# Per-half storage for the gate maximum and sum in the PEER choice phase on the Vector engine

A Trainium2 kernel in raw Bass, reviewed for correctness before it was run.

## The reference

~~~python
import jax, jax.numpy as jnp
from jax import lax
import numpy as np
D_MODEL = 1024
BATCH = 1
SEQ = 256
DEPTH = 2
GRID_W = 64
CTX_LEN = 256
N_MIXERS = 4
ALPHA = (2 * DEPTH) ** 0.25
BETA = (8 * DEPTH) ** -0.25
LN_EPS = 1e-5
RMS_EPS = 1e-6
NEG_INF = -1e30
ROPE_THETA = 10000.0
Q_BLOCK = 128
F32 = jnp.float32
HGRN_HEADS = 8
HGRN_DK = D_MODEL // HGRN_HEADS
HGRN_DV = D_MODEL // HGRN_HEADS
GLA_CHUNK = 64
SWA_Q_HEADS = 16
SWA_KV_HEADS = 4
SWA_HEAD_DIM = D_MODEL // SWA_Q_HEADS
SWA_WINDOW = 128
NA_HEADS = 16
NA_HEAD_DIM = D_MODEL // NA_HEADS
NA_WIN_ROWS = 8
NA_WIN_COLS = 16
GQA_Q_HEADS = 8
GQA_KV_HEADS = 2
GQA_HEAD_DIM = D_MODEL // GQA_Q_HEADS
PEER_HEADS = 8
PEER_NKEYS = 128
PEER_N = PEER_NKEYS * PEER_NKEYS
PEER_DQ = 256
PEER_TOPK = 16
PEER_CHUNK = 128
kernel_name = 'hybrid_diffusion_hgrn2_swa_natten_gqa_peer'
def layer_norm(x, g, b):
    xf = x.astype(F32)
    mu = jnp.mean(xf, axis=-1, keepdims=True)
    var = jnp.mean(jnp.square(xf - mu), axis=-1, keepdims=True)
    return ((xf - mu) * lax.rsqrt(var + LN_EPS) * g + b).astype(x.dtype)
def rms_norm(x, g):
    xf = x.astype(F32)
    return (xf * lax.rsqrt(jnp.mean(jnp.square(xf), axis=-1, keepdims=True) + RMS_EPS) * g).astype(x.dtype)
def axial_rope(x):
    n_tok, dh = x.shape[1], x.shape[-1]
    t = jnp.arange(n_tok)
    pos = jnp.stack([t // GRID_W, t % GRID_W]).astype(F32)
    d_axis = dh // 2
    inv = ROPE_THETA ** (-jnp.arange(0, d_axis, 2, dtype=F32) / d_axis)
    ang = pos[:, :, None] * inv
    cos = jnp.cos(ang)[:, :, None, :].astype(x.dtype)
    sin = jnp.sin(ang)[:, :, None, :].astype(x.dtype)
    parts = []
    for a, xa in enumerate(jnp.split(x, 2, axis=-1)):
        x1, x2 = jnp.split(xa, 2, axis=-1)
        parts.append(jnp.concatenate([x1 * cos[a] - x2 * sin[a], x2 * cos[a] + x1 * sin[a]], axis=-1))
    return jnp.concatenate(parts, axis=-1)
def qkv_heads(h, w_in, hq, hkv, dh):
    z = h @ w_in
    bsz, n_tok, _ = z.shape
    q = z[..., :hq * dh].reshape(bsz, n_tok, hq, dh)
    k = z[..., hq * dh:(hq + hkv) * dh].reshape(bsz, n_tok, hkv, dh)
    v = z[..., (hq + hkv) * dh:].reshape(bsz, n_tok, hkv, dh)
    return q, k, v
def attend(q, k, v, bias=None, sink=None):
    bsz, lq, hq, dh = q.shape
    hkv = k.shape[2]
    grp = hq // hkv
    s = jnp.einsum('bqhgd,bkhd->bhgqk', q.reshape(bsz, lq, hkv, grp, dh), k).astype(F32) * (dh ** -0.5)
    if bias is not None:
        s = s + bias
    if sink is None:
        p = jax.nn.softmax(s, axis=-1)
    else:
        sk = jnp.broadcast_to(sink.astype(F32).reshape(1, hkv, grp, 1, 1), s.shape[:-1] + (1,))
        p = jax.nn.softmax(jnp.concatenate([s, sk], axis=-1), axis=-1)[..., :-1]
    o = jnp.einsum('bhgqk,bkhd->bqhgd', p.astype(v.dtype), v)
    return o.reshape(bsz, lq, hq, dh)
def unblock(o):
    nb, bsz, blk, h, dh = o.shape
    return o.transpose(1, 0, 2, 3, 4).reshape(bsz, nb * blk, h * dh)
def gla_chunkwise(q, k, v, logf, s0):
    bsz, h, n_tok, _ = q.shape
    n_chunks = n_tok // GLA_CHUNK
    tri = jnp.tril(jnp.ones((GLA_CHUNK, GLA_CHUNK), bool))
    def chunks(a):
        return a.reshape(bsz, h, n_chunks, GLA_CHUNK, a.shape[-1]).transpose(2, 0, 1, 3, 4)
    def step(state, inp):
        qb, kb, vb, gb = inp
        b = jnp.cumsum(gb, axis=2)
        rel = jnp.where(tri[:, :, None], b[:, :, :, None, :] - b[:, :, None, :, :], -jnp.inf)
        att = jnp.einsum('bhtk,bhsk,bhtsk->bhts', qb, kb, jnp.exp(rel))
        o = jnp.einsum('bhts,bhsv->bhtv', att, vb) + jnp.einsum('bhtk,bhkv->bhtv', qb * jnp.exp(b), state)
        b_end = b[:, :, -1:, :]
        state = jnp.exp(b_end[:, :, 0, :, None]) * state + jnp.einsum('bhsk,bhsv->bhkv', kb * jnp.exp(b_end - b), vb)
        return state, o
    state, o = lax.scan(step, s0, (chunks(q), chunks(k), chunks(v), chunks(logf)))
    return o.transpose(1, 2, 0, 3, 4).reshape(bsz, h, n_tok, -1), state
def hgrn2_mixer(hx, hc, w_in, lb, norm_g, w_out, with_ctx):
    def gates(h):
        bsz, n_tok, _ = h.shape
        q, i, f_fw, f_bw, g = jnp.split(h @ w_in, 5, axis=-1)
        heads = lambda a: a.reshape(bsz, n_tok, HGRN_HEADS, -1).transpose(0, 2, 1, 3).astype(F32)
        def decay(fz):
            f = lb + (1.0 - lb) * jax.nn.sigmoid(fz.astype(F32))
            return heads(1.0 - f), heads(jnp.log(f))
        return heads(jax.nn.silu(q)), heads(i), decay(f_fw), decay(f_bw), g
    def readout(o, g):
        bsz, _, n_tok, _ = o.shape
        o = rms_norm(o.transpose(0, 2, 1, 3), norm_g).reshape(bsz, n_tok, D_MODEL)
        return (o.astype(g.dtype) * jax.nn.silu(g)) @ w_out
    flip = lambda a: jnp.flip(a, axis=2)
    qc, vc, (kcf, lcf), (kcb, lcb), gc = gates(hc)
    s0 = jnp.zeros((hc.shape[0], HGRN_HEADS, HGRN_DK, HGRN_DV), F32)
    oc_f, sc_f = gla_chunkwise(qc, kcf, vc, lcf, s0)
    oc_b, sc_b = gla_chunkwise(flip(qc), flip(kcb), flip(vc), flip(lcb), s0)
    qx, vx, (kxf, lxf), (kxb, lxb), gx = gates(hx)
    ox_f, _ = gla_chunkwise(qx, kxf, vx, lxf, sc_f)
    ox_b, _ = gla_chunkwise(flip(qx), flip(kxb), flip(vx), flip(lxb), sc_b)
    yx = readout(ox_f + flip(ox_b), gx)
    yc = readout(oc_f + flip(oc_b), gc) if with_ctx else None
    return yx, yc
def swa_mixer(hx, hc, w_in, sink, w_out, with_ctx):
    bsz, s_len, _ = hx.shape
    qx, kx, vx = qkv_heads(hx, w_in, SWA_Q_HEADS, SWA_KV_HEADS, SWA_HEAD_DIM)
    qc, kc, vc = qkv_heads(hc, w_in, SWA_Q_HEADS, SWA_KV_HEADS, SWA_HEAD_DIM)
    qx, kx = axial_rope(qx), axial_rope(kx)
    pad = ((0, 0), (SWA_WINDOW, SWA_WINDOW), (0, 0), (0, 0))
    kp, vp = jnp.pad(kx, pad), jnp.pad(vx, pad)
    span = Q_BLOCK + 2 * SWA_WINDOW
    ctx_bias = jnp.zeros((Q_BLOCK, kc.shape[1]), F32)
    def block(n):
        start = n * Q_BLOCK
        q = lax.dynamic_slice_in_dim(qx, start, Q_BLOCK, axis=1)
        k = lax.dynamic_slice_in_dim(kp, start, span, axis=1)
        v = lax.dynamic_slice_in_dim(vp, start, span, axis=1)
        qpos = start + jnp.arange(Q_BLOCK)
        kpos = start - SWA_WINDOW + jnp.arange(span)
        ok = (jnp.abs(qpos[:, None] - kpos[None, :]) <= SWA_WINDOW) & (kpos[None, :] >= 0) & (kpos[None, :] < s_len)
        bias = jnp.concatenate([jnp.where(ok, 0.0, NEG_INF), ctx_bias], axis=-1)
        return attend(q, jnp.concatenate([k, kc], axis=1), jnp.concatenate([v, vc], axis=1), bias, sink)
    yx = unblock(lax.map(block, jnp.arange(s_len // Q_BLOCK))) @ w_out
    yc = attend(qc, kc, vc, sink=sink).reshape(bsz, hc.shape[1], D_MODEL) @ w_out if with_ctx else None
    return yx, yc
def na_mixer(hx, hc, w_in, rpb, w_out, with_ctx):
    bsz, s_len, _ = hx.shape
    rows = s_len // GRID_W
    wr = min(NA_WIN_ROWS, rows)
    qx, kx, vx = qkv_heads(hx, w_in, NA_HEADS, NA_HEADS, NA_HEAD_DIM)
    qc, kc, vc = qkv_heads(hc, w_in, NA_HEADS, NA_HEADS, NA_HEAD_DIM)
    col = jnp.arange(GRID_W)
    cstart = jnp.clip(col - NA_WIN_COLS // 2, 0, GRID_W - NA_WIN_COLS)
    col_ok = (col[None, :] >= cstart[:, None]) & (col[None, :] < cstart[:, None] + NA_WIN_COLS)
    dcol = jnp.clip(col[None, :] - col[:, None] + NA_WIN_COLS - 1, 0, 2 * NA_WIN_COLS - 2)
    ctx_bias = jnp.zeros((NA_HEADS, GRID_W, kc.shape[1]), F32)
    def row_block(r):
        rstart = jnp.clip(r - wr // 2, 0, rows - wr)
        q = lax.dynamic_slice_in_dim(qx, r * GRID_W, GRID_W, axis=1)
        k = lax.dynamic_slice_in_dim(kx, rstart * GRID_W, wr * GRID_W, axis=1)
        v = lax.dynamic_slice_in_dim(vx, rstart * GRID_W, wr * GRID_W, axis=1)
        drow = rstart + jnp.arange(wr) - r + NA_WIN_ROWS - 1
        rel = rpb[:, drow[None, :, None], dcol[:, None, :]].astype(F32)
        bias = jnp.where(col_ok[:, None, :], rel, NEG_INF).reshape(NA_HEADS, GRID_W, wr * GRID_W)
        bias = jnp.concatenate([bias, ctx_bias], axis=-1)[None, :, None]
        return attend(q, jnp.concatenate([k, kc], axis=1), jnp.concatenate([v, vc], axis=1), bias)
    yx = unblock(lax.map(row_block, jnp.arange(rows))) @ w_out
    yc = attend(qc, kc, vc).reshape(bsz, hc.shape[1], D_MODEL) @ w_out if with_ctx else None
    return yx, yc
def gqa_mixer(hx, hc, w_in, q_norm, k_norm, w_out, with_ctx):
    bsz, s_len, _ = hx.shape
    qx, kx, vx = qkv_heads(hx, w_in, GQA_Q_HEADS, GQA_KV_HEADS, GQA_HEAD_DIM)
    qc, kc, vc = qkv_heads(hc, w_in, GQA_Q_HEADS, GQA_KV_HEADS, GQA_HEAD_DIM)
    qx, kx = axial_rope(rms_norm(qx, q_norm)), axial_rope(rms_norm(kx, k_norm))
    qc, kc = rms_norm(qc, q_norm), rms_norm(kc, k_norm)
    k_all = jnp.concatenate([kx, kc], axis=1)
    v_all = jnp.concatenate([vx, vc], axis=1)
    def block(n):
        return attend(lax.dynamic_slice_in_dim(qx, n * Q_BLOCK, Q_BLOCK, axis=1), k_all, v_all)
    yx = unblock(lax.map(block, jnp.arange(s_len // Q_BLOCK))) @ w_out
    yc = attend(qc, kc, vc).reshape(bsz, hc.shape[1], D_MODEL) @ w_out if with_ctx else None
    return yx, yc
def peer_ffn(tokens, wq, sub_keys, u, v):
    n_tok, d = tokens.shape
    def chunk(h):
        t = h.shape[0]
        q = (h @ wq).reshape(t, PEER_HEADS, 2, PEER_DQ // 2)
        s = jnp.einsum('thpd,hpnd->thpn', q, sub_keys).astype(F32)
        sv, si = lax.top_k(s, PEER_TOPK)
        cand_s = (sv[:, :, 0, :, None] + sv[:, :, 1, None, :]).reshape(t, PEER_HEADS, -1)
        cand_i = (si[:, :, 0, :, None] * PEER_NKEYS + si[:, :, 1, None, :]).reshape(t, PEER_HEADS, -1)
        best_s, best = lax.top_k(cand_s, PEER_TOPK)
        idx = jnp.take_along_axis(cand_i, best, axis=-1)
        gate = jax.nn.softmax(best_s, axis=-1)
        act = jax.nn.gelu(jnp.einsum('td,thkd->thk', h, u[idx]).astype(F32))
        return jnp.einsum('thk,thkd->td', (gate * act).astype(v.dtype), v[idx])
    out = lax.map(chunk, tokens.reshape(n_tok // PEER_CHUNK, PEER_CHUNK, d))
    return out.reshape(n_tok, d)
def setup_inputs(seed: int = 0) -> dict:
    key = jax.random.key(seed)
    ks = iter(jax.random.split(key, 32))
    nrm = lambda shape, scale: jax.random.normal(next(ks), shape, F32) * scale
    occ = [len(range(m, DEPTH, N_MIXERS)) for m in range(N_MIXERS)]
    d = D_MODEL
    out_scale = d ** -0.5 * BETA
    return {
        'x': nrm((BATCH, SEQ, d), 1.0),
        'c': nrm((BATCH, d), 1.0),
        'ctx': nrm((BATCH, CTX_LEN, d), 1.0),
        'c_ctx': nrm((d,), 1.0),
        'mod_w': nrm((DEPTH, d, 6 * d), d ** -0.5),
        'mod_b': nrm((DEPTH, 6 * d), 0.02),
        'ln_g': 1.0 + nrm((DEPTH, 2, d), 0.02),
        'ln_b': nrm((DEPTH, 2, d), 0.02),
        'peer_wq': nrm((DEPTH, d, PEER_HEADS * PEER_DQ), d ** -0.5),
        'peer_keys': nrm((DEPTH, PEER_HEADS, 2, PEER_NKEYS, PEER_DQ // 2), (PEER_DQ // 2) ** -0.5),
        'peer_u': nrm((DEPTH, PEER_N, d), d ** -0.5),
        'peer_v': nrm((DEPTH, PEER_N, d), BETA),
        'hgrn_w_in': nrm((occ[0], d, 5 * d), d ** -0.5),
        'hgrn_lb_logits': nrm((DEPTH + 1, HGRN_HEADS * HGRN_DK), 0.1),
        'hgrn_norm_g': 1.0 + nrm((occ[0], HGRN_DV), 0.02),
        'hgrn_w_out': nrm((occ[0], d, d), out_scale),
        'swa_w_in': nrm((occ[1], d, (SWA_Q_HEADS + 2 * SWA_KV_HEADS) * SWA_HEAD_DIM), d ** -0.5),
        'swa_sink': nrm((occ[1], SWA_Q_HEADS), 0.1),
        'swa_w_out': nrm((occ[1], SWA_Q_HEADS * SWA_HEAD_DIM, d), out_scale),
        'na_w_in': nrm((occ[2], d, 3 * NA_HEADS * NA_HEAD_DIM), d ** -0.5),
        'na_rpb': nrm((occ[2], NA_HEADS, 2 * NA_WIN_ROWS - 1, 2 * NA_WIN_COLS - 1), 0.02),
        'na_w_out': nrm((occ[2], NA_HEADS * NA_HEAD_DIM, d), out_scale),
        'gqa_w_in': nrm((occ[3], d, (GQA_Q_HEADS + 2 * GQA_KV_HEADS) * GQA_HEAD_DIM), d ** -0.5),
        'gqa_q_norm': 1.0 + nrm((occ[3], GQA_HEAD_DIM), 0.02),
        'gqa_k_norm': 1.0 + nrm((occ[3], GQA_HEAD_DIM), 0.02),
        'gqa_w_out': nrm((occ[3], GQA_Q_HEADS * GQA_HEAD_DIM, d), out_scale),
    }
def reference(x, c, ctx, c_ctx, mod_w, mod_b, ln_g, ln_b, peer_wq, peer_keys, peer_u, peer_v,
              hgrn_w_in, hgrn_lb_logits, hgrn_norm_g, hgrn_w_out,
              swa_w_in, swa_sink, swa_w_out,
              na_w_in, na_rpb, na_w_out,
              gqa_w_in, gqa_q_norm, gqa_k_norm, gqa_w_out):
    lower_bounds = jnp.cumsum(jax.nn.softmax(hgrn_lb_logits.astype(F32), axis=0), axis=0)
    cond_x = jax.nn.silu(c)
    cond_c = jax.nn.silu(c_ctx)
    for i in range(DEPTH):
        kind, occ = i % N_MIXERS, i // N_MIXERS
        last = i == DEPTH - 1
        mx = jnp.split((cond_x @ mod_w[i] + mod_b[i])[:, None, :], 6, axis=-1)
        mc = jnp.split(cond_c @ mod_w[i] + mod_b[i], 6, axis=-1)
        hx = x * (1.0 + mx[1]) + mx[0]
        hc = ctx * (1.0 + mc[1]) + mc[0]
        if kind == 0:
            yx, yc = hgrn2_mixer(hx, hc, hgrn_w_in[occ], lower_bounds[i], hgrn_norm_g[occ], hgrn_w_out[occ], not last)
        elif kind == 1:
            yx, yc = swa_mixer(hx, hc, swa_w_in[occ], swa_sink[occ], swa_w_out[occ], not last)
        elif kind == 2:
            yx, yc = na_mixer(hx, hc, na_w_in[occ], na_rpb[occ], na_w_out[occ], not last)
        else:
            yx, yc = gqa_mixer(hx, hc, gqa_w_in[occ], gqa_q_norm[occ], gqa_k_norm[occ], gqa_w_out[occ], not last)
        x = layer_norm(ALPHA * x + mx[2] * yx, ln_g[i, 0], ln_b[i, 0])
        tokens = (x * (1.0 + mx[4]) + mx[3]).reshape(-1, D_MODEL)
        if not last:
            ctx = layer_norm(ALPHA * ctx + mc[2] * yc, ln_g[i, 0], ln_b[i, 0])
            tokens = jnp.concatenate([tokens, (ctx * (1.0 + mc[4]) + mc[3]).reshape(-1, D_MODEL)], axis=0)
        y = peer_ffn(tokens, peer_wq[i], peer_keys[i], peer_u[i], peer_v[i])
        n_lat = x.shape[0] * x.shape[1]
        x = layer_norm(ALPHA * x + mx[5] * y[:n_lat].reshape(x.shape), ln_g[i, 1], ln_b[i, 1])
        if not last:
            ctx = layer_norm(ALPHA * ctx + mc[5] * y[n_lat:].reshape(ctx.shape), ln_g[i, 1], ln_b[i, 1])
    return x
_drawn_inputs = setup_inputs
def setup_inputs(seed=0):
    import zlib
    import numpy as np
    out = dict(_drawn_inputs(seed))
    spreads = {}
    factors = {'hgrn_lb_logits': 7.898, 'hgrn_norm_g': 3.844, 'swa_sink': 64.0}
    for name, (base, spread) in spreads.items():
        noise = np.random.default_rng([zlib.crc32(name.encode()), seed]).standard_normal(out[name].shape)
        drawn = base * np.exp(spread * noise) if base else spread * noise
        out[name] = __import__('jax').numpy.asarray(drawn.astype(out[name].dtype))
    for name, factor in factors.items():
        out[name] = (out[name] * factor).astype(out[name].dtype)
    return out
~~~

## The kernel before

This version failed with a data race:

~~~text
RaceCondition: Single-core race (core 0)
WRITE(arena) without proper synchronization with prior op READ(arena) which is DVE instruction #740, but this WRITE is only synchronized with DVE instructions through #739.
Prior Instruction I-6981 : DVE TensorTensor wait:S[vector_steps]>=374 out=[dt.float32@arena_set+27392:[[32768, 128], [1, 128]]] in=[dt.float32@arena_set+26368:[[32768, 128], [1, 128]], dt.float32@arena_set+27520:[[32768, 128], [1, 8], [0, 16]]] op=AluOpType.mult  update:S[vector_steps]++1
Current Instruction I-6986 : DVE TensorCopy out=[dt.float32@arena_set+27520:[[32768, 128], [1, 8]]] in=[dt.float32@arena_set+26496:[[32768, 128], [16, 8]]]  update:S[vector_steps]++1
~~~

Parts that the change does not touch are left out, as marked.

~~~python
from contextlib import ExitStack
import numpy as np
import concourse.bass as bass
from concourse import mybir
F32 = mybir.dt.float32
F32R = mybir.dt.float32r
U32 = mybir.dt.uint32
U8 = mybir.dt.uint8
ALU = mybir.AluOpType
ACT = mybir.ActivationFunctionType
AX = mybir.AxisListType
P = 128
D = 1024
KT = D // P
SEQ = 256
CTX = 256
TOK = SEQ + CTX
NB = TOK // P
DEPTH = 2
ALPHA = (2 * DEPTH) ** 0.25
LN_EPS = 1e-5
RMS_EPS = 1e-6
HEADS = 8
LEVELS = 8
CHUNKS = 6
WCOLS = 512
MOD_TILES = DEPTH * CHUNKS * D // WCOLS
HCOLS = 5 * P
WSLOT = KT * HCOLS
SWA_Q, SWA_KV, SWA_D = 16, 4, 64
SWA_SCALE = SWA_D ** -0.5
PH = 8
TOPK = 16
ACT_T = 5
NK = 128
PT_ = 256
PASSES = 3
LOWEST = -3.4e38
SCORE_MASK = -1e30
C_ID, C_IOTA, C_ONE, C_ROT, C_COS, C_SIN, C_MASK = 0, 128, 256, 384, 512, 768, 1024
C_KEEP, C_ALL = 384, 1024 + 256
# ... lines 42 to 58 left out
def build(nc, a):
    ctx = ExitStack()
    with ctx:
        def sem(name):
            return ctx.enter_context(nc.semaphore(name))
        def sb(name, shape, dt=F32):
            return ctx.enter_context(nc.sbuf_tensor(name, shape, dt))
        modd = nc.dram_tensor("mod_scratch", [2, DEPTH * CHUNKS * D], F32, kind="Internal").ap()
        xs = nc.dram_tensor("x_scratch", [NB, P, D], F32, kind="Internal").ap()
# ... lines 68 to 84 left out
        banks = [ctx.enter_context(nc.psum_tensor(f"bank{i}", [P, 512], F32)) for i in range(8)]
# ... lines 86 to 96 left out
        W = [0, WSLOT]
        A_HT = 2 * WSLOT
        A_OT = A_HT + 4096
        A_HD = A_OT + 4096
        HD = 6144
        A_KT = A_HD + 2 * HD
        A_ST = A_KT + 768
# ... lines 104 to 109 left out
        A_LN = A_HD + 1024
# ... lines 111 to 130 left out
        setup_v = sem("setup_vector")
        cond_done = sem("cond_done")
        mod_pe = [sem(f"mod_product{i}") for i in range(2)]
        mod_v = [sem(f"mod_biased{i}") for i in range(2)]
        mod_out = sem("mod_stored")
        mod_back = sem("mod_reloaded")
        mod_t = sem("mod_transposed")
        mod_c = sem("mod_columns")
        x_in = sem("x_loaded")
        xT_pe = sem("x_transposed")
        hT_done = sem("hT_ready")
        hT_h = sem("hT_high")
        hT_l = sem("hT_low")
        hw_h = sem("head_weights_high")
        hw_l = sem("head_weights_low")
        proj = sem("head_projected")
        vproj = sem("head_values_projected")
        sig = sem("head_sigmoids")
        vsb = sem("head_values_copied")
        init = sem("head_scaled")
        lvl = sem("level_products")
        lvlcp = sem("level_copied_out")
        upd = sem("level_decays_applied")
        kc_sb = sem("level_keys_ready")
        kt_pe = sem("keys_transposed")
        kt_sb = sem("keys_copied")
        ds = sem("state_products")
        st_done = sem("states_ready")
        o_pe = sem("head_output")
        sq_done = sem("head_squares")
        ss_pe = sem("head_square_sums")
        ms_a = sem("head_mean_squares")
        rms_p = sem("head_scales")
        y_done = sem("head_finished")
        rdiag = sem("head_scale_diagonals")
        rbc = sem("head_scales_spread")
        onorm = sem("head_normalised")
        ln_in = sem("ln_rows_loaded")
        ln_res = sem("ln_residual_loaded")
        y_pe = sem("mixer_output")
        y_used = sem("mixer_output_used")
        ln_v = sem("ln_variances")
        ln_p = sem("ln_scales")
        ln_r = sem("ln_statistics")
        ln_n = sem("ln_normalised")
        ln_o = sem("ln_finished")
        x_out = sem("x_stored")
        x1T = sem("tokens_transposed")
        h1 = sem("tokens_modulated")
        hh = sem("tokens_high_part")
        hl = sem("tokens_low_part")
        keys_in = sem("keys_loaded")
        qw_h = [sem(f"query_weights_high{i}") for i in range(4)]
        qw_l = [sem(f"query_weights_low{i}") for i in range(4)]
        qw_pe = [sem(f"query_products{i}") for i in range(4)]
        pq_sb = sem("queries_copied")
        ps_pe = sem("score_products")
        ps_sb = sem("scores_copied")
        jch = sem("choices_made")
        jon = sem("column_numbers_ready")
        ex_v = sem("gate_shifted")
        ex_a = sem("gate_exponentials")
        ch_t = sem("choices_transposed")
        ch_sb = sem("choices_copied")
        onehot = [sem(f"onehots{i}") for i in range(2)]
        coleq = [sem(f"column_onehots{i}") for i in range(2)]
        colw = [sem(f"columns_weighed{i}") for i in range(2)]
        g_pe = [sem(f"gate_products{i}") for i in range(2)]
        g_sb = [sem(f"gates_stored{i}") for i in range(2)]
        u_in = [sem(f"u_loaded{i}") for i in range(2)]
        v_in = [sem(f"v_loaded{i}") for i in range(2)]
        u_h = [sem(f"u_high{i}") for i in range(2)]
        u_l = [sem(f"u_low{i}") for i in range(2)]
        v_h = [sem(f"v_high{i}") for i in range(2)]
        v_l = [sem(f"v_low{i}") for i in range(2)]
        s_pe = [sem(f"expert_scores{i}") for i in range(2)]
        s_act = [sem(f"expert_gelus{i}") for i in range(2)]
        p_do = [sem(f"expert_weights{i}") for i in range(2)]
        p_h = [sem(f"weights_high{i}") for i in range(2)]
        p_l = [sem(f"weights_low{i}") for i in range(2)]
        y_ac = [sem(f"expert_outputs{i}") for i in range(2)]
        qk_pe = sem("swa_projected")
        qk_sb = sem("swa_copied")
        rot_pe = sem("swa_rotated")
        rope = sem("swa_roped")
        sv_pe = sem("swa_values_projected")
        sv_sb = sem("swa_values_copied")
        at_s = sem("swa_scores")
        at_m = sem("swa_maxima")
        at_e = sem("swa_exponentials")
        at_d = sem("swa_diagonals")
        at_t = sem("swa_probs_transposed")
        at_tc = sem("swa_probs_copied")
        at_o = sem("swa_outputs")
        at_oc = sem("swa_outputs_copied")
        swa_c = sem("swa_constants_loaded")
        lnv = sem("ln_scaled")
        jon2 = sem("column_numbers_masked")
        dstep = sem("vector_steps")
        B_HF = 2 * WSLOT
        B_K = B_HF + 2048
        B_Q = B_K + 2048
        B_S = B_Q + 1024
        B_C = B_S + 4096
        B_E = B_C + 2048
        B_F = B_E + 2048
        B_R = B_F + 2048
        assert B_R + 3328 <= 128 * PT_
        hf = ar(B_HF, 2048, k=KT, t=PT_)
        qp = ar(B_Q, 1024, c=4, t=PT_)
        sc = ar(B_S, 4096, b=2, m=16, n=NK)
        kp = ar(B_K, 2048, m=16, n=NK)
        cand = ar(B_C, 1024, c=2, h=2, a=TOPK, b=TOPK)
        eqa = ar(B_E, 2048, h=PH, k=TOPK, a=TOPK)
        eqb = ar(B_F, 2048, h=PH, k=TOPK, a=TOPK)
        sv = ar(B_R + 2048, 512, b=2, m=16, k=TOPK)
        si = ar(B_R + 2560, 512, b=2, m=16, k=TOPK)
        sif = ar(B_R + 512, 256, m=16, k=TOPK)
        bs = ar(B_R + 768, 256, b=2, h=PH, k=TOPK)
        bi = ar(B_R + 3072, 256, b=2, h=PH, k=TOPK)
        ba = ar(B_R + 1024, 128, h=PH, k=TOPK)
        bb = ar(B_R + 1152, 128, h=PH, k=TOPK)
        af = ar(B_R + 1280, 128, h=PH, k=TOPK)
        bf = ar(B_R + 1408, 128, h=PH, k=TOPK)
        ijt = ar(B_R + 1536, 384, c=3, m=128)
        gsum = ar(B_R + 1920, 8)
        gate = arena[:, :].rearrange("p (t j) -> p t j", j=NK)
        def weight_parts(m):
            return [(u, v)[m // 2][:, m % 2, :].rearrange("p (k n) -> p k n", k=KT) for u, v in ((u_hi, v_hi), (u_lo, v_lo))]
        T_WOUT0, T_WQ0, T_QKV, T_WOUT1, T_WQ1 = MOD_TILES, MOD_TILES + 2, MOD_TILES + 6, MOD_TILES + 9, MOD_TILES + 11
        def wt(slot):
            return ar(W[slot], KT * WCOLS, k=KT, n=WCOLS)
        def wh(slot):
            return ar(W[slot], WSLOT, k=KT, n=HCOLS)
        ORDER = ([("loop", i) for i in range(MOD_TILES)] + [("head", i) for i in range(HEADS)]
                 + [("wout0", i) for i in range(2)] + [("wqa", i) for i in range(4)] + [("wqb", i) for i in range(4)]
                 + [("qkv", i) for i in range(3)] + [("wout1", i) for i in range(2)] + [("wqc", i) for i in range(4)])
        RING = {n: k for k, n in enumerate(ORDER)}
        SRC = {"wout0": T_WOUT0, "wqa": T_WQ0, "wqb": T_WQ0, "qkv": T_QKV, "wout1": T_WOUT1, "wqc": T_WQ1}
        def onehots(buf, slot):
            return buf[:, slot, :].rearrange("p (t j) -> p t j", t=8)
        A_MOD = 2 * WSLOT
        MODN = DEPTH * CHUNKS * D
        modsb = arena[0:2, A_MOD:A_MOD + MODN]
        A_RAW = A_MOD + MODN
        modraw = arena[0:96, A_RAW:A_RAW + 256].rearrange("p (l d) -> p l d", l=DEPTH)
        condraw = arena[0:16, A_RAW + 256:A_RAW + 384]
        lbraw = arena[0:24, A_RAW + 384:A_RAW + 512]
        lvlraw = ar(A_RAW + 512, LEVELS * P)
        def mcol(layer, s, chunk, k):
            n = s * 48 + chunk * KT + k
            return modcol[:, layer, n:n + 1]
        def hd(slot, off, n):
            return arena[:, A_HD + slot * HD + off:A_HD + slot * HD + off + n]
        O_Q, O_QD, O_KD, O_C, O_G, O_V, O_AT = 0, 512, 1536, 2560, 4608, 5120, 5632
        def coff(k):
            return O_C + 2048 - (2048 >> k)
        def hap(slot, off, *dims):
            return bass.AP(tensor=arena[:, 0:1].tensor, offset=A_HD + slot * HD + off,
                           ap=[[128 * PT_, P]] + [list(d) for d in dims])
        def level_operand(slot, off, m, blk):
            return hap(slot, off + blk * P, (2 * m, P // (2 * m)), (TOK + m, 2), (1, m))
        def rmsdiag(h):
            return u_raw[:, h % 2, 0:TOK]
        kc = ijw[:, :, :].rearrange("p (s a) t -> p s (a t)", s=2)
        KTr = ar(A_KT, 768, c=6, k=P)
        STr = ar(A_ST, 768, c=6, k=P)
        FW, BW = [0, 1, 2], [1, 0, 3]
        CHAIN = FW + BW
        A_Q1 = A_OT + 2048
        A_K1 = A_HD + 4096
        q1 = ar(A_Q1, 2048, j=8, t=SEQ)
        k1 = ar(A_K1, 1024, j=2, t=TOK)
        v1 = ar(A_K1 + 1024, 1024, b=NB, c=256)
        c1 = ar(A_K1 + 2048, C_ALL - C_KEEP)
        o1 = ar(A_OT, 2048, j=8, t=SEQ)
        rawq = ar(A_K1 + 2048 + 1024, 1024, s=2, t=512)
        rtmp = ar(A_K1 + 2048 + 2048, 1024, s=2, t=512)
        prb = ar(A_K1 + 2048 + 1024, 1024, s=2, t=512)
        prT = ar(A_K1 + 2048 + 2048, 1024, s=2, t=512)
        diag = ar(A_K1 + 2048 + 3072, 256, s=2, t=P)
        assert A_K1 + 2048 + 3072 + 256 <= 128 * PT_
        rot = c1[:, C_ROT - C_KEEP:C_ROT - C_KEEP + P]
        cos = c1[:, C_COS - C_KEEP:C_COS - C_KEEP + SEQ]
        sin = c1[:, C_SIN - C_KEEP:C_SIN - C_KEEP + SEQ]
        wmask = c1[:, C_MASK - C_KEEP:C_MASK - C_KEEP + 256].rearrange("p (b k) -> p b k", b=2)
        assert B_C == A_LN
        PASS_LAYER = [0, 0, 1]
        PASS_S = [0, 1, 1]
        LN_BASE = [4, 6, 10]
        LN1_BASE = [0, 8]
        PAIRS = NK // 2
        ON_PE = [*mod_pe, lvl, ds, ss_pe, o_pe, *g_pe, *y_ac]
        ON_ACT = [*g_sb, ms_a]
        ON_DVE = [*mod_v, *u_l, *v_l, *p_l, *p_do]
        def in_hand(eng, sems):
            for x in sems:
                eng.sem_inc(x, 1)
        block = ctx.enter_context(nc.Block())
        @block.sync
        def _(sp):
            def tile(name, i):
                k = RING[(name, i)]
                s = k % 2
                was, at = ORDER[k - 2]
                if was == "head":
                    sp.wait_ge(vproj, at + 1)
                elif was in ("wout0", "wout1"):
                    sp.wait_ge(y_pe, 4 * (at + 1) if was == "wout0" else 8 + 2 * (at + 1))
                elif was == "qkv":
                    sp.wait_ge(qk_pe if at < 2 else sv_pe, 4 * (at + 1) if at < 2 else 4)
                else:
                    sp.wait_ge(qw_l[3], 4 * ["wqa", "wqb", "wqc"].index(was) + at + 1)
                sp.dma_start(ar(W[s], KT * WCOLS), a["wst"][SRC[name] + i]).then_inc(w_loaded[s], 16)
            sp.dma_start(const[:, :], a["const"][:, 0:C_KEEP]).then_inc(const_in, 16)
            sp.dma_start(condraw[0:8, :], a["c_ctx"].rearrange("(k d) -> k d", d=P)).then_inc(cond_in, 16)
            sp.dma_start(condraw[8:16, :], a["c"].rearrange("o (k d) -> (o k) d", d=P)).then_inc(cond_in, 16)
            sp.dma_start(lbraw[:, :], a["lb"].rearrange("r (h d) -> (r h) d", d=P)).then_inc(cond_in, 16)
            sp.dma_start(ng, a["ng"].rearrange("o d -> d o")).then_inc(cond_in, 16)
            sp.dma_start(sink, a["sink"].partition_broadcast(P)).then_inc(cond_in, 16)
            sp.dma_start(lvlraw, a["lvlmask"]).then_inc(lvlmask_in, 16)
            for s in range(2):
                sp.dma_start(modsb[s:s + 1, :], a["mod_b"].rearrange("(o l) n -> o (l n)", o=1)).then_inc(bias_in, 16)
            with sp.Fori(0, MOD_TILES // 2) as n:
                for s in range(2):
                    sp.wait_ge(mod_pe[s], 1 + n)
                    sp.dma_start(ar(W[s], KT * WCOLS), a["wst"][2 * n + s]).then_inc(w_loaded[s], 16)
            MT = MOD_TILES // 2
            for s in range(2):
                sp.wait_ge(mod_pe[s], 1 + MT)
                sp.dma_start(ar(W[s], WSLOT), a["whd"][s]).then_inc(w_loaded[s], 16)
            for s in range(2):
                sp.wait_ge(mod_v[s], 1 + MT)
            sp.dma_start(modd[:, :], modsb[:, :]).then_inc(mod_out, 16)
            sp.wait_ge(mod_out, 16)
            rows = modd.rearrange("s (l r d) -> s l r d", l=DEPTH, d=P)
            for l in range(DEPTH):
                for s in range(2):
                    sp.dma_start(modraw[s * 48:s * 48 + 48, l, :], rows[s, l]).then_inc(mod_back, 16)
            for b in range(2):
                sp.dma_start(xtok[:, b, :], a["ctx"][0, b * P:b * P + P, :]).then_inc(x_in, 16)
                sp.dma_start(xtok[:, 2 + b, :], a["x"][0, b * P:b * P + P, :]).then_inc(x_in, 16)
            with sp.Fori(1, HEADS // 2) as n:
                for s in range(2):
                    sp.wait_ge(vproj, 2 * n + (s - 1))
                    sp.dma_start(ar(W[s], WSLOT), a["whd"][2 * n + s]).then_inc(w_loaded[s], 16)
            def ln_rows(layer, which, streams, base, blocks, src):
                sp.dma_start(ln_g, a["ln_g"][layer, which].partition_broadcast(P)).then_inc(ln_in, 16)
                sp.dma_start(ln_b, a["ln_b"][layer, which].partition_broadcast(P)).then_inc(ln_in, 16)
                chunk = 2 if which == 0 else 5
                at = (layer * CHUNKS + chunk) * D
# ... lines 382 to 446 left out
        def _(pe):
# ... lines 448 to 479 left out
            MT = MOD_TILES // 2
# ... lines 481 to 584 left out
            def peer(p):
# ... lines 586 to 634 left out
                with pe.Fori(0, PT_ // 16) as n:
                    for q in range(2):
                        N = n + p * (PT_ // 16)
# ... lines 638 to 746 left out
        def _(act):
# ... lines 748 to 763 left out
            MT = MOD_TILES // 2
# ... lines 765 to 952 left out
        def _(dve):
            V = nc.vector
# ... lines 955 to 1027 left out
                        dve.wait_ge(init, h + 1)
                    else:
                        dve.wait_ge(upd, 7 * h + l - 1)
                    V.tensor_tensor(hap(slot, coff(k + 1), (1, 2 * blocks)), hap(slot, coff(k), (2, 2 * blocks)), hap(slot, coff(k) + 1, (2, 2 * blocks)), ALU.mult)
                    V.tensor_tensor(qv, qv, cq, ALU.mult)
                    V.tensor_tensor(kv, kv, ck, ALU.mult).then_inc(upd, 1)
                    V.copy_predicated(at, lvlmask[:, l, :].unsqueeze(1).broadcast_to([P, NB, P]), src).then_inc(lvlcp, 1)
                    if more and l in (2, 4):
                        low_w(h + 1, 1 - slot, l // 2 + 1)
                if more2:
                    low_w(h + 2, slot, 0)
            def states(h, slot):
                decay = lambda d, b: hd(slot, coff(7) + 4 * (1 - d) + b, 1)
                dve.wait_ge(o_pe, 1 + h)
                dve.wait_ge(upd, 7 * h + 7)
                for d in range(2):
                    dve.wait_ge(ds, 1 + 2 * h + d + 1)
                    for i in range(3):
                        src = banks[5 + d][:, i * P:(i + 1) * P]
                        if i == 0:
                            ins = V.tensor_copy(STr[:, 3 * d, :], src)
                        else:
                            ins = V.scalar_tensor_tensor(STr[:, 3 * d + i, :], STr[:, 3 * d + i - 1, :], decay(d, CHAIN[3 * d + i]), src, ALU.mult, ALU.add)
                        if d == 1 and i == 2:
                            ins.then_inc(st_done, 1)
                        else:
                            link(ins)
            def finish(h, slot):
                dve.wait_ge(sq_done, h + 1)
                V.scalar_tensor_tensor(arena[:, bass.ds(A_OT + h * TOK, TOK)] if not isinstance(h, int) else oT[:, h, :],
                                       banks[4][:, :], ng, hd(slot, O_G, TOK), ALU.mult, ALU.mult).then_inc(y_done, 1)
            def head(h, slot, more, more2=True):
                levels(h, slot, more, more2)
                states(h, slot)
                if more:
                    scale_head(h + 1, 1 - slot)
                finish(h, slot)
            for k in range(KT):
                dve.wait_ge(hT_h, k + 1)
                V.tensor_tensor(hT_lo[:, :, k, :], hT[:, k, :].rearrange("p (s t) -> p s t", s=2),
                                hT_hi[:, :, k, :], ALU.subtract).then_inc(hT_l, 1)
            for c in range(2, 4):
                low_w(0, 0, c)
            low_w(1, 1, 0)
            scale_head(0, 0)
            PER = 2 * (5 + 5)
            with dve.Fori(0, HEADS // 2 - 1) as n:
                st_.enter(n, PER)
                head(2 * n, 0, True)
                head(2 * n + 1, 1, True)
            st_.leave(HEADS // 2 - 1)
            head(HEADS - 2, 0, True, False)
            head(HEADS - 1, 1, False, False)
            dve.wait_ge(rms_p, 1)
            for h in range(HEADS):
                if h >= 2:
                    dve.wait_ge(rbc, h - 1)
                V.tensor_tensor(rmsdiag(h).rearrange("p (b t) -> p b t", b=NB), ident.unsqueeze(1).broadcast_to([P, NB, P]),
                                stat[:, h * NB:(h + 1) * NB].unsqueeze(2).broadcast_to([P, NB, P]), ALU.mult).then_inc(rdiag, 1)
                if h:
                    dve.wait_ge(rbc, h)
                    V.tensor_tensor(oT[:, h - 1, :], banks[(h - 1) % 4][:, :], oT[:, h - 1, :], ALU.mult).then_inc(onorm, 1)
            dve.wait_ge(rbc, HEADS)
            V.tensor_tensor(oT[:, HEADS - 1, :], banks[(HEADS - 1) % 4][:, :], oT[:, HEADS - 1, :], ALU.mult).then_inc(onorm, 1)
            def norms(base, blocks, bank0, rows_in, res_in, stream):
                dve.wait_ge(ln_in, rows_in)
                dve.wait_ge(ln_res, res_in)
                done = []
                def front(i, b):
                    st = stat[:, (i % 4) * 20:(i % 4) * 20 + 20]
                    for half in range(2):
                        cols = slice(512 * half, 512 * half + 512)
                        ins = V.tensor_tensor(ln_t[:, i % 4, cols], banks[bank0 + 2 * i + half][:, :], ln_m[:, stream(b), cols], ALU.mult)
                        did(ins)
                    st_.wait()
                    link(V.scalar_tensor_tensor(ln_x[:, b, :], ln_x[:, b, :], ALPHA, ln_t[:, i % 4, :], ALU.mult, ALU.add))
                    for half in range(2):
                        did(V.bn_stats(st[:, 6 * half:6 * half + 6], ln_x[:, b, 512 * half:512 * half + 512]))
                    st_.wait()
                    link(V.bn_aggr(st[:, 12:14], st[:, 0:12]))
                    V.tensor_scalar(st[:, 13:14], st[:, 13:14], LN_EPS, None, ALU.add).then_inc(ln_v, 1)
                    dve.wait_ge(ln_p, base + i + 1)
                    V.scalar_tensor_tensor(st[:, 15:16], st[:, 12:13], -1.0, st[:, 14:15], ALU.mult, ALU.mult).then_inc(ln_r, 1)
                def back(i, b):
                    dve.wait_ge(ln_n, base + i + 1)
                    V.tensor_tensor(ln_t[:, i % 4, :], ln_t[:, i % 4, :], ln_g, ALU.mult).then_inc(lnv, 1)
                for i, b in enumerate(blocks):
                    front(i, b)
                    if i:
                        back(i - 1, blocks[i - 1])
                back(len(blocks) - 1, blocks[len(blocks) - 1])
            dve.wait_ge(y_pe, 8)
            norms(0, list(range(4)), 0, 64, 64, lambda b: b // 2)
            def top16(rows):
                stages = (lambda v, i, x: V.max(v[:, 0:8], x),
                          lambda v, i, x: V.max_index(i[:, 0:8], v[:, 0:8], x),
                          lambda v, i, x: V.match_replace(x, v[:, 0:8], x, LOWEST),
                          lambda v, i, x: V.max(v[:, 8:16], x),
                          lambda v, i, x: V.max_index(i[:, 8:16], v[:, 8:16], x))
                for stage in stages:
                    for v, i, x in rows:
                        did(stage(v, i, x))
                    st_.wait()
            def peer(p):
                layer, s = PASS_LAYER[p], PASS_S[p]
                for k in range(KT):
                    dve.wait_ge(hh, 8 * p + k + 1)
                    V.tensor_tensor(h_lo[:, k, :], hf[:, k, :], h_hi[:, k, :], ALU.subtract).then_inc(hl, 1)
                dve.wait_ge(x_out, 16 * LN_BASE[p])
                siu = si.bitcast(U32)
                biu = bi.bitcast(U32)
                for i in range(4):
                    for b in range(2):
                        dve.wait_ge(ps_sb, 2 * (4 * p + i) + b + 1)
                        top16([(sv[:, b, m, :], siu[:, b, m, :], sc[:, b, m, :]) for m in range(4 * i, 4 * i + 4)])
                        svh = sv[:, b, 4 * i:4 * i + 4, :].rearrange("p (h c) k -> p h c k", c=2)
                        did(V.tensor_tensor(cand[:, b], svh[:, :, 0, :].unsqueeze(3).broadcast_to([P, 2, TOPK, TOPK]),
                                            svh[:, :, 1, :].unsqueeze(2).broadcast_to([P, 2, TOPK, TOPK]), ALU.add))
                    st_.wait()
                    top16([(bs[:, b, 2 * i + h, :], biu[:, b, 2 * i + h, :], cand[:, b, h, :, :].rearrange("p a b -> p (a b)"))
                           for b in range(2) for h in range(2)])
                for b in range(2):
                    if b:
                        dve.wait_ge(jon2, 2 * p + b)
                    did(V.tensor_copy(sif.rearrange("p m k -> p (m k)"), siu[:, b, :, :].rearrange("p m k -> p (m k)")))
                    link(V.tensor_copy(gsum, bs[:, b, :, 0]))
                    V.tensor_tensor(bs[:, b], bs[:, b], gsum.unsqueeze(2).broadcast_to([P, PH, TOPK]), ALU.subtract).then_inc(ex_v, 1)
                    did(V.tensor_scalar(ba.bitcast(U32), biu[:, b], 4, None, ALU.logical_shift_right))
                    link(V.tensor_scalar(bb.bitcast(U32), biu[:, b], TOPK - 1, None, ALU.bitwise_and))
                    did(V.tensor_copy(bf, bb.bitcast(U32)))
                    link(V.tensor_copy(af, ba.bitcast(U32)))
                    i16 = iota[:, 0:TOPK].unsqueeze(1).unsqueeze(1).broadcast_to([P, PH, TOPK, TOPK])
                    V.tensor_tensor(eqb, bf.unsqueeze(3).broadcast_to([P, PH, TOPK, TOPK]), i16, ALU.is_equal).then_inc(jon, 1)
                    link(V.tensor_tensor(eqa, af.unsqueeze(3).broadcast_to([P, PH, TOPK, TOPK]), i16, ALU.is_equal))
                    sih = sif.rearrange("p (h c) k -> p h c k", c=2)
                    link(V.tensor_tensor(eqa, eqa, sih[:, :, 0, :].unsqueeze(2).broadcast_to([P, PH, TOPK, TOPK]), ALU.mult))
                    if b:
                        dve.wait_ge(ch_t, 2 * p + b)
                    did(V.tensor_reduce(ijt[:, 0, :].rearrange("p (h k) -> p h k", h=PH), eqa, AX.X, ALU.add))
                    dve.wait_ge(ex_a, 2 * p + b + 1)
                    link(V.tensor_reduce(gsum, bs[:, b], AX.X, ALU.add))
                    link(V.reciprocal(gsum, gsum))
                    did(V.tensor_tensor(ijt[:, 2, :].rearrange("p (h k) -> p h k", h=PH), bs[:, b], gsum.unsqueeze(2).broadcast_to([P, PH, TOPK]), ALU.mult))
                    dve.wait_ge(jon2, 2 * p + b + 1)
                    V.tensor_reduce(ijt[:, 1, :].rearrange("p (h k) -> p h k", h=PH), eqb, AX.X, ALU.add).then_inc(jch, 1)
                dve.wait_ge(ch_sb, 2 * p + 2)
                with dve.Fori(0, PT_ // 16) as n:
                    for q in range(2):
                        N = n + p * (PT_ // 16)
                        dve.wait_ge(g_pe[q], 1 + 2 * N)
                        number = lambda c, m: ijw[:, c, bass.ds(16 * n + 8 * q, m)].unsqueeze(2).broadcast_to([P, m, NK])
                        key = lambda m: iota.unsqueeze(1).broadcast_to([P, m, NK])
                        V.tensor_tensor(onehots(v_raw, q)[:, 0:ACT_T, :], number(1, ACT_T), key(ACT_T), ALU.is_equal).then_inc(coleq[q], 1)
                        for t in range(ACT_T, 8):
                            j_t, w_t = (ijw[:, c, bass.ds(16 * n + (8 * q + t), 1)] for c in (1, 2))
                            V.tensor_scalar(onehots(v_raw, q)[:, t, :], iota, j_t, w_t, ALU.is_equal, ALU.mult)
                        V.tensor_tensor(onehots(u_raw, q), number(0, 8), key(8), ALU.is_equal).then_inc(onehot[q], 1)
                def low_u(q, N):
                    dve.wait_ge(u_h[q], N + 1)
                    V.tensor_tensor(u_lo[:, q, :], u_raw[:, q, :], u_hi[:, q, :], ALU.subtract).then_inc(u_l[q], 1)
                def step(j, q, N, nq, nN, more=True):
                    if more:
                        low_u(nq, nN)
                    dve.wait_ge(s_act[q], N + 1)
                    dve.wait_ge(p_l[q], 1 + N)
                    V.tensor_tensor(prod[:, q, :], act_s[:, q, :], gate[:, :, j] if isinstance(j, int) else gate[:, :, bass.ds(j, 1)].rearrange("p t o -> p (t o)"), ALU.mult).then_inc(p_do[q], 1)
                    dve.wait_ge(v_h[q], N + 1)
                    V.tensor_tensor(v_lo[:, q, :], v_raw[:, q, :], v_hi[:, q, :], ALU.subtract).then_inc(v_l[q], 1)
                    dve.wait_ge(p_h[q], N + 1)
                    V.tensor_tensor(p_lo[:, q, :], prod[:, q, :], p_hi[:, q, :], ALU.subtract).then_inc(p_l[q], 1)
                N0 = p * PAIRS
                for q in range(2):
                    dve.wait_ge(g_sb[q], 1 + 2 * (PT_ // 16) * (p + 1))
                low_u(0, N0)
                step(0, 0, N0, 1, N0)
                with dve.Fori(0, PAIRS - 1) as n:
                    step(2 * n + 1, 1, n + N0, 0, n + N0 + 1)
                    step(2 * n + 2, 0, n + N0 + 1, 1, n + N0 + 1)
                step(NK - 1, 1, N0 + PAIRS - 1, 0, 0, more=False)
                dve.wait_ge(y_ac[1], 1 + PAIRS * (p + 1))
                norms(LN_BASE[p], [2 * s, 2 * s + 1], 2, 16 * [7, 10, 16][p], 16 * [6, 8, 12][p], lambda b: s)
            peer(0)
            peer(1)
            dve.wait_ge(x_out, 16 * 8)
            dve.wait_ge(swa_c, 16)
            for i in range(10):
                if i < 8:
                    dst, lo = q1[:, i, :], 0
                else:
                    dst, lo = k1[:, i - 8, CTX:TOK], CTX
                raw = rawq[:, i % 2, lo:lo + SEQ]
                dve.wait_ge(qk_sb, i + 1)
                did(V.tensor_tensor(dst, raw, cos, ALU.mult))
                if i >= 8:
                    did(V.tensor_copy(k1[:, i - 8, 0:CTX], rawq[:, i % 2, 0:CTX]))
                dve.wait_ge(rot_pe, i + 1)
                link(V.tensor_tensor(rtmp[:, i % 2, 0:SEQ], banks[2 + i % 2][:, 0:SEQ], sin, ALU.mult))
                V.tensor_tensor(dst, dst, rtmp[:, i % 2, 0:SEQ], ALU.add).then_inc(rope, 1)
            def out_copy(i):
                j, half, b = i // 4, i % 2, (i // 2) % 2
                rows = slice(half * SWA_D, (half + 1) * SWA_D)
                dve.wait_ge(at_o, i + 1)
                V.tensor_copy(o1[rows, j, b * P:(b + 1) * P], banks[4 + i % 2][rows, 0:P]).then_inc(at_oc, 1)
            def maxima(i):
                j, half = i // 4, i % 2
                hq = (2 * (j // 4) + half) * 4 + j % 4
                st = stat[:, (i % 4) * 20:(i % 4) * 20 + 20]
                dve.wait_ge(at_s, i + 1)
                did(V.tensor_copy(st[:, 5:6], sink[:, hq:hq + 1]))
                link(V.reduce_max(st[:, 0:1], banks[i % 2][:, :], AX.X))
                link(V.tensor_scalar(st[:, 1:2], st[:, 0:1], SWA_SCALE, sink[:, hq:hq + 1], ALU.mult, ALU.max))
                V.tensor_scalar(st[:, 2:3], st[:, 1:2], -1.0, None, ALU.mult).then_inc(at_m, 1)
            maxima(0)
            for i in range(32):
                st = stat[:, (i % 4) * 20:(i % 4) * 20 + 20]
                if i < 31:
                    maxima(i + 1)
                dve.wait_ge(at_e, i + 1)
                link(V.tensor_tensor(st[:, 6:7], st[:, 3:4], st[:, 4:5], ALU.add))
                link(V.reciprocal(st[:, 7:8], st[:, 6:7]))
                if i >= 2:
                    dve.wait_ge(at_t, i - 1)
                V.tensor_scalar(diag[:, i % 2, :], ident, st[:, 7:8], None, ALU.mult).then_inc(at_d, 1)
                if i:
                    out_copy(i - 1)
            out_copy(31)
            dve.wait_ge(y_pe, 12)
            norms(8, [2, 3], 0, 16 * 13, 16 * 10, lambda b: 1)
            peer(2)
        @block.gpsimd
        def _(pool):
            G = nc.gpsimd
            def norms(base, blocks):
                def shift(i):
                    pool.wait_ge(lnv, base + i + 1)
                    G.tensor_tensor(ln_x[:, blocks[i], :], ln_t[:, i % 4, :], ln_b, ALU.add).then_inc(ln_o, 1)
                for i in range(len(blocks)):
                    st = stat[:, (i % 4) * 20:(i % 4) * 20 + 20]
                    pool.wait_ge(ln_v, base + i + 1)
                    G.tensor_tensor(st[:, 14:15], st[:, 13:14], neg_half, ALU.pow).then_inc(ln_p, 1)
                    if i:
                        shift(i - 1)
                shift(len(blocks) - 1)
            pool.wait_ge(setup_v, 1)
            pool.wait_ge(ms_a, 1 + HEADS)
            ms = stat[:, 0:HEADS * NB]
            G.tensor_tensor(ms, ms, neg_half.broadcast_to([P, HEADS * NB]), ALU.pow).then_inc(rms_p, 1)
            norms(0, range(4))
            def peer(p):
                s = PASS_S[p]
                for i in range(4):
# ... lines 1279 to 1283 left out
                for b in range(2):
                    pool.wait_ge(jon, 2 * p + b + 1)
                    sih = sif.rearrange("p (h c) k -> p h c k", c=2)
                    G.tensor_tensor(eqb, eqb, sih[:, :, 1, :].unsqueeze(2).broadcast_to([P, PH, TOPK, TOPK]), ALU.mult).then_inc(jon2, 1)
                norms(LN_BASE[p], [2 * s, 2 * s + 1])
            peer(0)
# ... lines 1290 to 1321 left out
def kernel(**inputs):
# ... lines 1323 to 1347 left out
    args = {k[3:]: nc.dram_tensor(k, v.shape, mybir.dt.from_np(v.dtype), kind="ExternalInput").ap() for k, v in arrays.items()}
    args["out"] = nc.dram_tensor("out", (1, SEQ, D), F32, kind="ExternalOutput").ap()
# ... lines 1350 to 1353 left out
~~~

## The change

The PEER choice phase turns the top-16 scores of two 128-token halves into gates. For each half it copies the leading score per head into a small buffer, subtracts it, and later reuses the buffer for the sum of exponentials and its reciprocal. The change gives each half its own eight columns of that buffer. The second half can then start without waiting for the first half's last multiply, and no extra Vector-engine wait is needed.

~~~diff
--- before.py
+++ after.py
@@ -252,9 +252,9 @@
         bb = ar(B_R + 1152, 128, h=PH, k=TOPK)
         af = ar(B_R + 1280, 128, h=PH, k=TOPK)
         bf = ar(B_R + 1408, 128, h=PH, k=TOPK)
         ijt = ar(B_R + 1536, 384, c=3, m=128)
-        gsum = ar(B_R + 1920, 8)
+        gsums = ar(B_R + 1920, 16, b=2, h=PH)
         gate = arena[:, :].rearrange("p (t j) -> p t j", j=NK)
         def weight_parts(m):
             return [(u, v)[m // 2][:, m % 2, :].rearrange("p (k n) -> p k n", k=KT) for u, v in ((u_hi, v_hi), (u_lo, v_lo))]
         T_WOUT0, T_WQ0, T_QKV, T_WOUT1, T_WQ1 = MOD_TILES, MOD_TILES + 2, MOD_TILES + 6, MOD_TILES + 9, MOD_TILES + 11
@@ -1149,8 +1149,9 @@
                 for b in range(2):
                     if b:
                         dve.wait_ge(jon2, 2 * p + b)
                     did(V.tensor_copy(sif.rearrange("p m k -> p (m k)"), siu[:, b, :, :].rearrange("p m k -> p (m k)")))
+                    gsum = gsums[:, b, :]
                     link(V.tensor_copy(gsum, bs[:, b, :, 0]))
                     V.tensor_tensor(bs[:, b], bs[:, b], gsum.unsqueeze(2).broadcast_to([P, PH, TOPK]), ALU.subtract).then_inc(ex_v, 1)
                     did(V.tensor_scalar(ba.bitcast(U32), biu[:, b], 4, None, ALU.logical_shift_right))
                     link(V.tensor_scalar(bb.bitcast(U32), biu[:, b], TOPK - 1, None, ALU.bitwise_and))
~~~

## The check

The check is the build for the chip, then a run in the instruction-level simulator with its race detector on. The run must end, and the outputs must be finite and agree with the reference within bounds. The ways it can end:

A. it passes
B. a data race: two accesses to the same memory (SBUF, PSUM or DRAM) that nothing orders, a PSUM bank conflict among them
C. a semaphore race: a wait that different increments can meet, or an increment or clear that is not ordered with a wait and can change what the wait sees
D. deadlock or hang: instructions wait on each other for ever, whether the build finds the cycle, the simulator stops, or the run times out
E. NaN or inf turns up in an output or on the way
F. wrong values: finite, but they differ from the reference by more than the check allows
G. a read of memory that was never written or still holds another tile's data, or an access out of bounds
H. the build refuses the kernel: no space, an operand or instruction that the hardware rules do not allow, or a check of the builder such as low-precision accumulation
I. the chip stops the program with an error

## The review, before the run

**The reported race.** Half 0 ends with `did(V.tensor_tensor(ijt[:, 2, :]..., gsum...))` (#740). `did` appears to increment `dstep` without waiting. The reduce into `ijt[:, 1, :]` (#741) and the `sif` copy (#742) follow, then half 1's `link(V.tensor_copy(gsum, bs[:, b, :, 0]))` (#743). The last known wait covers #739, so #743 overwrote columns that #740 might still be reading. Half 0 now uses 27520..27527 and half 1 uses 27528..27535, so #743 no longer shares bytes with #740.

**Other accesses in that window.**
- #742 writes `sif`. Its DVE reader, the `eqa` multiply, is linked before #739. Its Pool reader is covered by `dve.wait_ge(jon2, 2 * p + b)`. The failing run executed #742 without complaint.
- #743 reads `bs[:, 1]`, written by `top16`, whose stages each end in `st_.wait()`.
- The wait after #743 covers #740 to #742. Half 1's later writes to `ba`, `bb`, `bf`, `af`, `eqa` and `eqb` therefore follow all of half 0's DVE reads.
- `ijt` is also read by PE. `dve.wait_ge(ch_t, 2 * p + b)` precedes half 1's first write to it.
- Inside half 1, the sum written to `gsum` follows the subtract's read, with several links between. Half 0 has the same pattern and ran.

**Space.** B_R = 25600. `ijt` ends at B_R+1920, `gsums` covers B_R+1920..1935, and `sv` starts at B_R+2048. No visible view uses the gap. The older arena users of those columns are the head decays, LN rows, `prT` and `gate`. Their visible bounds put the added columns in the same ranges as the old ones, so the waits that protected the old eight should protect these.

**Reuse across passes.** `gate` covers the whole arena. The gate products consume `onehot`, which DVE produces after `ch_sb`, hence after both halves. The next pass writes `gsums[0]` after `y_ac`, the LN waits, `x_out` and many links.

**Shapes and names.** `gsums[:, b, :]` is [P, 8], as before, and `unsqueeze(2).broadcast_to([P, PH, TOPK])` still fits. `gsum` is assigned before its first use in each trip. A use of the old `gsum` in omitted code would be a name error, but the visible softmax sum and reciprocal are all on DVE.

**Counts.** No increment or wait was added or removed. `ex_v`, `jon`, `jch` and the `dstep` total are unchanged.

**Code the failing run did not reach.**
- Gate loop: each one-hot slot is rewritten only after `g_pe[q]`.
- Expert steps: `prod` is protected by `p_l[q] >= 1 + N` and by the earlier `p_h` wait. `u_lo` and `v_lo` follow `u_h` and `v_h`. Protection of old PE reads rests on omitted ACT waits.
- SWA rope: `rtmp[:, i % 2]` is rewritten two trips later, with the previous trip's link covering its reader.
- SWA softmax: the `stat` slot has period 4, and `at_e` plus the links cover its old readers. `diag` waits on `at_t`.
- LayerNorm: Pool's read of `ln_t` ends before `ln_o` and `x_out`, which DVE waits for before the next use. Pool issues `pow(i)` before `shift(i-1)`, so there is no wait cycle.

**Numerics.** Same operations on the same values. Every column of `gsums` is written before it is read.

**Least trust.** The unexecuted remainder deserves the least trust: the gate stores over the whole arena and the ACT, PE and SP code that is not shown. A second race there would have been hidden by the first. The visible DVE stream yields no other unsynchronised overlap.

Chances: A 0.76, B 0.13, C 0.02, D 0.02, E 0.01, F 0.03, G 0.01, H 0.02, I 0.00.

Forecast: A

## The result

The version passed the check.

## Why

The report names two instructions that can be placed in the code by address. B_R is 25600, so 27520 is B_R+1920, the start of the old `gsum`. The prior read takes 26368 (B_R+768, `bs` half 0) times `gsum` and writes 27392, which is `ijt[:, 2, :]`. The later write reads 26496, `bs` half 1, with step 16. So half 0's gate multiply (#740) met half 1's copy `link(V.tensor_copy(gsum, bs[:, b, :, 0]))`.

In the visible code, two Vector instructions stand between them: the reduce into `ijt[:, 1, :]` and the `sif` copy. The copy is therefore #743. The detector credited it with Vector work only through #739, by place the reciprocal. Program order on one engine did not count as an order.

**The reported pair.** `gsums = ar(B_R + 1920, 16, b=2, h=PH)` with `gsum = gsums[:, b, :]` puts half 0 in 27520..27527 and half 1 in 27528..27535. The read and the write share no byte, so no wait is needed. The run before raced at this place, the run after did not, and the diff touches nothing else.

**Reuse inside a half.** The subtract reads `gsum` and raises `ex_v`; the sum overwrites `gsum` after `dve.wait_ge(ex_a, 2 * p + b + 1)` and several links. The sum and the reciprocal are both linked, so the multiply reads a finished value.

**Reuse over passes.** Half 0's columns are next overwritten by the gate stores of the same pass, since `gate` covers the whole arena, and as `gsums` in the following pass. The Vector one-hots, which by their names feed the gate products (that code is left out), follow half 1's links and the `ch_sb` wait. Before the following pass come also the gate loop, the expert steps and `y_ac`. The detector's wording, "through #739", treats Vector completion as a prefix, so a later link covers the earlier multiply.

**Other buffers at the seam.** `sif` is rewritten after `dve.wait_ge(jon2, 2 * p + b)`, which covers Pool's read of the old numbers; the linked `eqa` multiply covers the Vector read. Half 1 rewrites `ijt` after `dve.wait_ge(ch_t, 2 * p + b)`.

**Space.** `ijt` ends at 27520 and `sv` starts at 27648. The sixteen columns end at 27535, inside the gap. `prT` and `gate` cover the old and the new columns alike, so the waits between phases serve both.

**Variants to tell apart (not run).**
- Binding `gsum` to half 0 in both trips brings the same race back.
- Starting the pair at B_R+1912 would lay its first half over the last eight columns of `ijt[:, 2, :]`.
- Giving the copy its own half but leaving the sum and the multiply on half 0 would make half 1's subtract right, yet half 1's sum would write columns that half 0 used; links lie between by then, so that form might pass.

**Not settled.** The bodies of `did`, `link` and `st_` are left out; their effect is inferred from the report and the names. The pass covers the rest of the kernel in one simulated run, but does not show which of its waits are needed. A wait before the copy, in place of the second buffer, was not run.

## On a chip

The Trainium skill's page on VectorE's perf modes says that the pipeline drain does not make a same-engine read after write safe without a semaphore; it gives no measurement for a write after a read, the kind of pair repaired here. The page on ScalarE's activation LUTs reports `exp` measured off by up to 165 ULP for inputs in [1,2), and 187 computed from the tables over [-10,10]; nothing shown tells whether the simulator reproduces such errors, so the closeness of the values on a chip is open.

## The review in hindsight

The review was right, and the deciding step was to turn the report into offsets: half 0 in 27520..27527, half 1 in 27528..27535, with the reader at #740 and the writer at #743. It then asked what else the missing wait had left unordered in that window, and closed `sif`, `bs`, `ijt` and the `eqa`/`eqb` buffers one by one with a wait or a link. It also checked the gap up to `sv` before accepting the larger buffer.

It rightly named the part after the old stop as the place of least trust, since the first race had kept the run from reaching it, and put its second-largest chance on B. For the sum overwriting `gsum` after the subtract it cited "several links between", which is right; if the Activation engine waits on `ex_v` before it raises `ex_a`, as the names suggest (its code is left out), `dve.wait_ge(ex_a, 2 * p + b + 1)` orders the pair as well. This does not alter the conclusion.

## What to carry to other kernels

When a race is cured by a second buffer, take the offsets from the report, show that the two accesses now share no byte, and find what orders the next use of each half. Then look at every other buffer touched between the last wait and the next one, because the separate buffer adds no ordering for them. Check the enlarged buffer against its neighbours and against views that cover the same columns in other phases. Program order on the Vector engine is not an order for the detector: here it credited the write only with the instructions a wait had covered.
